# A change to a kernel

A Trainium2 kernel in Tile for eight cores. Each change is traced through the code before it is run; then its result is given, and at the end why.

## The inputs

From the reference program:

~~~python
D_MODEL = 1024
BATCH = 1
SEQ = 512
DEPTH = 1
ATTN_HEADS = 8
ATTN_HEAD_DIM = 64
ATTN_WIDTH = ATTN_HEADS * ATTN_HEAD_DIM
HGRN_HEADS = 8
HGRN_HEAD_DIM = 64
HGRN_WIDTH = HGRN_HEADS * HGRN_HEAD_DIM
MIX_WIDTH = ATTN_WIDTH + HGRN_WIDTH
IN_SIZES = (ATTN_WIDTH, ATTN_WIDTH, ATTN_WIDTH, HGRN_WIDTH, HGRN_WIDTH, HGRN_WIDTH, HGRN_WIDTH)
IN_WIDTH = sum(IN_SIZES)
MOBA_BLOCK = 256
MOBA_TOPK = 3
Q_BLOCK = 64
HGRN_CHUNK = 64
N_BUCKETS = 32
MAX_DISTANCE = 128
N_GROUPS = 4
EXPERTS_PER_GROUP = 4
N_EXPERTS = N_GROUPS * EXPERTS_PER_GROUP
EXPERT_TOPK = 2
D_EXPERT = 512
LN_EPS = 1e-5
RMS_EPS = 1e-6
DEEPNORM_ALPHA = (2.0 * DEPTH) ** 0.25
DEEPNORM_BETA = (8.0 * DEPTH) ** -0.25
kernel_name = 'hybrid_moba_hgrn2_hiermoe_deepnorm'
_drawn_inputs = setup_float32
def setup_float32(seed: int = 0) -> dict:
    key = jax.random.key(0)
    ks = jax.random.split(key, 20)
    f32 = jnp.float32
    nrm = lambda k, shape: jax.random.normal(k, shape, f32)
    beta = DEEPNORM_BETA
    col_scale = jnp.concatenate([jnp.full((s,), sc, f32) for s, sc in
                                 zip(IN_SIZES, (1.0, 1.0, beta, 1.0, 1.0, beta, 1.0))])
    return {
        'x': nrm(ks[0], (BATCH, SEQ, D_MODEL)),
        'w_in': nrm(ks[1], (DEPTH, D_MODEL, IN_WIDTH)) * D_MODEL ** -0.5 * col_scale,
        't5_bias': nrm(ks[2], (N_BUCKETS, ATTN_HEADS)) * 0.5,
        'hgrn_lb_logits': nrm(ks[3], (DEPTH + 1, HGRN_WIDTH)) * 0.5,
        'hgrn_norm_w': 1.0 + 0.01 * nrm(ks[4], (DEPTH, HGRN_WIDTH)),
        'w_o': nrm(ks[5], (DEPTH, MIX_WIDTH, D_MODEL)) * MIX_WIDTH ** -0.5 * beta,
        'ln1_g': 1.0 + 0.01 * nrm(ks[6], (DEPTH, D_MODEL)),
        'ln1_b': 0.01 * nrm(ks[7], (DEPTH, D_MODEL)),
        'w_group': nrm(ks[8], (DEPTH, D_MODEL, N_GROUPS)) * D_MODEL ** -0.5,
        'b_group': 0.01 * nrm(ks[9], (DEPTH, N_GROUPS)),
        'w_expert': nrm(ks[10], (DEPTH, N_GROUPS, D_MODEL, EXPERTS_PER_GROUP)) * D_MODEL ** -0.5,
        'b_expert': 0.01 * nrm(ks[11], (DEPTH, N_GROUPS, EXPERTS_PER_GROUP)),
        'w_gate': nrm(ks[12], (DEPTH, N_EXPERTS, D_MODEL, D_EXPERT)) * D_MODEL ** -0.5,
        'w_up': nrm(ks[13], (DEPTH, N_EXPERTS, D_MODEL, D_EXPERT)) * D_MODEL ** -0.5,
        'w_down': nrm(ks[14], (DEPTH, N_EXPERTS, D_EXPERT, D_MODEL)) * D_EXPERT ** -0.5 * beta,
        'ln2_g': 1.0 + 0.01 * nrm(ks[15], (DEPTH, D_MODEL)),
        'ln2_b': 0.01 * nrm(ks[16], (DEPTH, D_MODEL)),
    }
def setup_float32(seed=0):
    import zlib
    import numpy as np
    out = dict(_drawn_inputs(seed))
    spreads = {}
    factors = {'t5_bias': 3.17,
     'hgrn_lb_logits': 2.69,
     'hgrn_norm_w': 8.0,
     'ln1_g': 4.435,
     'ln1_b': 4.144,
     'b_group': 8.0,
     'b_expert': 8.0,
     'ln2_g': 5.722,
     'ln2_b': 5.715}
    for name, (base, spread) in spreads.items():
        noise = np.random.default_rng([zlib.crc32(name.encode()), seed]).standard_normal(out[name].shape)
        drawn = base * np.exp(spread * noise) if base else spread * noise
        out[name] = jnp.asarray(drawn.astype(out[name].dtype))
    for name, factor in factors.items():
        out[name] = (out[name] * factor).astype(out[name].dtype)
    return out
def setup_inputs():
    return {k: jnp.asarray(v).astype(jnp.bfloat16) for k, v in setup_float32(0).items()}
~~~

## The kernel

This version passes the check below. Parts that the changes do not touch are left out, as marked.

~~~python
import math
import numpy as np
import ml_dtypes
from contextlib import ExitStack
from concourse import mybir
import concourse.bass as bass
BF = mybir.dt.bfloat16
F16 = mybir.dt.float16
F32 = mybir.dt.float32
U8 = mybir.dt.uint8
ACT = mybir.ActivationFunctionType
ALU = mybir.AluOpType
AX = mybir.AxisListType
ALPHA = 2.0 ** 0.25
LN_EPS = 1e-5
RMS_EPS = 1e-6
GROUPS = [list(range(8))]
C8 = ("core_a", "core_b", "hbm")
def input_shard_spec():
    return {
        "t5_bias": (None, C8),
        "hgrn_lb_logits": (None, C8),
        "hgrn_norm_w": (None, C8),
        "w_gate": (None, C8, None, None),
        "w_up": (None, C8, None, None),
        "w_down": (None, C8, None, None),
    }
def _buckets(n):
    n = np.maximum(n, 0)
    nf = np.maximum(n, 1).astype(np.float32)
    large = 16 + (np.log(nf / np.float32(16)) / np.float32(math.log(8.0)) * np.float32(16)).astype(np.int32)
    return np.where(n < 16, n, np.minimum(large, 31))
def _consts():
    i = np.arange(128)
    r, c = i[:, None], i[None, :]
    cols = {}
    parts = []
    pos = 0
    def put(name, a):
        nonlocal pos
        cols[name] = (pos, pos + a.shape[1])
        parts.append(np.asarray(a, np.float32))
        pos += a.shape[1]
    def level(h):
        blk = (c // (2 * h)) * 2 * h
        ref = blk + h - 1
        return np.where(c > ref, (r > ref) & (r <= c), (r > c) & (r <= ref)) * 1.0
    put("ident", (r == c) * 1.0)
    mid = (c // 32) * 32 + 15
    diag = ((r > mid) & (r <= c)) * 1.0 - ((r > c) & (r <= mid)) * 1.0
# ... lines 51 to 54 left out
    put("ustrict", (r < c) * 1.0)
    put("iota", np.broadcast_to(c, (128, 128)) * 1.0)
    put("pair", (r % 64 == c % 64) / 1024.0)
    tt = np.zeros((128, 4, 64))
    for t in range(4):
        tt[:, t] = (np.arange(64)[None, :] == (r % 16) * 4 + t)
    put("blk64", (r // 64 == c // 64) / 64.0)
    put("sel", tt.reshape(128, 256))
    m = np.arange(640)
    dist = 511 - m
# ... lines 65 to 70 left out
    bf = ml_dtypes.bfloat16
    return cols, np.concatenate(parts, 1).astype(bf), oh.astype(bf), maskd
def kernel(tc, ins, outs):
    nc = tc.nc
# ... lines 75 to 78 left out
    rdram = nc.dram_tensor("rbias_scratch", [1, 640], BF)
    NOSYNC = mybir.DependencyInfo(mybir.DependencyClass.NoSync, mybir.DependencyReason.DATA)
    SYNC = mybir.DependencyInfo(mybir.DependencyClass.Sync, mybir.DependencyReason.DATA)
    with ExitStack() as st:
# ... lines 83 to 86 left out
        def T(shape, dt, name, tag=None):
            return sb.tile(shape, dt, name=name, tag=tag or name)
        cnt = [0]
        def PS(shape, dt=F32, pool="A"):
            cnt[0] += 1
            return pools[pool].tile(shape, dt, name="ps%s%d" % (pool, cnt[0]), tag="ps" + pool)
        mm = nc.tensor.matmul
        act = nc.scalar.activation
        V_, G_ = nc.vector, nc.gpsimd
        def tts(out, a, b, op, eng=V_):
            eng.tensor_tensor(out, a, b, op=op)
        def tsc(out, a, s1, op0, s2=None, op1=None, eng=V_):
            if op1 is None:
                eng.tensor_scalar(out, a, s1, None, op0=op0)
            else:
                eng.tensor_scalar(out, a, s1, s2, op0=op0, op1=op1)
        def stt(out, a, s, b, op0, op1, eng=V_, **kw):
            eng.scalar_tensor_tensor(out, a, s, b, op0=op0, op1=op1, **kw)
        nc.scalar.preload_act_table_set("natural_log_exp_and_others")
        cst = T([128, cnp.shape[1]], BF, "cst")
        cs = lambda n: cst[:, cols[n][0]:cols[n][1]]
        nc.scalar.dma_start(out=cst[:, 0:128], in_=ctab[:, 0:128])
        xs = T([128, 4, 1024], BF, "xs", "g0")
        xsrc = ins["x"][0].rearrange("(t p) d -> p t d", p=128)
        nc.scalar.dma_start(out=xs[:, 0, :], in_=xsrc[:, 0, :])
        nc.scalar.dma_start(out=xs[:, 1, :], in_=xsrc[:, 1, :])
# ... lines 113 to 117 left out
        V_.memset(warm[:], 0.0)
        nc.sync.dma_start(out=oh[:], in_=otab[:, :])
        nc.sync.dma_start(out=tb[0:32, :], in_=ins["t5_bias"][:, :])
        pid = nc.sync.partition_id()
        w = T([128, 8, 7, 64], BF, "w", "g2")
        wsrc = ins["w_in"][0].rearrange("(k p) (j h c) -> p k j h c", p=128, j=7, h=8)
        spq = [None]
        def SP(out, in_):
            d = nc.sync.dma_start(out=out, in_=in_)
            if spq[0] is not None:
                tc.add_manual_dep(d.ins, spq[0].ins.name, NOSYNC, reason="order")
            spq[0] = d
            return d
        def load_w(dst, src):
            SP(w[:, :, dst, :], wsrc[:, :, src, bass.ds(pid, 1), :].rearrange("p k h c -> p k (h c)"))
        AQ, AK, HQ, HF, HG, HI, AV = [slice(64 * i, 64 * i + 64) for i in range(7)]
# ... lines 134 to 141 left out
        prow = T([3, 128], BF, "prow")
        G_.dma_start(out=prow[0:2, :], in_=bass.AP(ins["hgrn_lb_logits"][:, :].tensor, 0, [[64, 2], [0, 2], [1, 64]]))
        G_.dma_start(out=prow[2:3, :], in_=bass.AP(ins["hgrn_norm_w"][:, :].tensor, 0, [[64, 1], [0, 2], [1, 64]]))
        lnr = T([16, 128], BF, "lnr")
        wrr = T([40, 128, 4], BF, "wrr")
        maskd = T([128, 2, 128], U8, "maskd")
        G_.dma_start(out=lnr[0:8, :], in_=ins["ln1_g"][0].rearrange("(c p) -> c p", p=128))
        G_.dma_start(out=lnr[8:16, :], in_=ins["ln1_b"][0].rearrange("(c p) -> c p", p=128))
        G_.dma_start(out=wrr[0:8], in_=ins["w_group"][0].rearrange("(c p) g -> c p g", p=128))
        G_.dma_start(out=wrr[8:40], in_=ins["w_expert"][0].rearrange("g (c p) e -> (g c) p e", p=128))
        G_.dma_start(out=maskd[:], in_=mtab[:, :, :])
        front = st.enter_context(ExitStack())
        front.enter_context(tc.manual_schedule(engines={mybir.EngineType.PE}))
        ident = cs("ident")
# ... lines 156 to 158 left out
        for _ in range(7):
# ... lines 160 to 175 left out
        wo = T([128, 8, 1024], BF, "wo")
# ... lines 177 to 186 left out
        lnb = T([128, 4, 512], BF, "lnb")
        for i, n in enumerate(("ln1_g", "ln1_b", "ln2_g", "ln2_b")):
            SP(lnb[:, i, :], bass.AP(ins[n][:, :].tensor, 0, [[512, 2], [0, 64], [1, 512]]))
        wg = T([128, 2, 8, 512], BF, "wg")
        wu = T([128, 2, 8, 512], BF, "wu")
        wd = T([128, 2, 4, 1024], BF, "wd")
        def load_e(tile, name, e):
            return SP(tile[:, e], ins[name][0, e].rearrange("(k p) f -> p k f", p=128))
        load_e(wg, "w_gate", 0)
# ... lines 196 to 217 left out
        psQ = PS([128, 256])
        def proj_feat(out, cs_):
            for k in range(8):
                for h in range(2):
                    mm(out[64 * h:64 * h + 64, :], lhsT=wv[:, k, cs_], rhs=xT[:, k, 256 * h:256 * h + 256], start=(k == 0), stop=(k == 7))
# ... lines 223 to 248 left out
        GW = T([128, 8, 20], F32, "GW")
        tts(GW[:], wrf[:], lnc[:, 0:8].unsqueeze(2).to_broadcast([128, 8, 20]), ALU.mult, eng=G_)
        GH = T([128, 8, 3, 20], F16, "GH")
# ... lines 252 to 266 left out
        psV = PS([128, 4, 128])
        def proj_v(t):
            for k in range(8):
                mm(psV[:, t, :], lhsT=xT[:, k, t * 128:(t + 1) * 128], rhs=wv[:, k, 320:448], start=(k == 0), stop=(k == 7))
# ... lines 271 to 283 left out
        D = [PS([128, 512]) for _ in range(2)]
# ... lines 285 to 295 left out
        def att_scores(i):
            n = 128 * (i + 1)
            ps = PS([128, 512], pool="B")
            mm(ps[:, 0:n], lhsT=aqT[:, 128 * i:128 * i + 128], rhs=akT[:, 0:n], start=True, stop=False)
            mm(ps[:, 0:n], lhsT=cs("flip"), rhs=wr[:, 512 - n:512], start=False, stop=True)
            nm = T([128, 1], F32, "nm%d" % i)
            V_.tensor_reduce(nm[:], ps[:, 0:n], axis=AX.X, op=ALU.max, negate=True)
            P = T([128, 512], BF, "P%d" % i)
            act(P[:, 0:n], ps[:, 0:n], ACT.Exp, bias=nm[:, 0:1], accum_out=rs[:, i:i + 1])
            V_.reciprocal(rs[:, 4 + i:5 + i], rs[:, i:i + 1])
            tsc(P[:, 0:n], P[:, 0:n], rs[:, 4 + i:5 + i], ALU.mult)
            Pt.append(P)
        PT = T([128, 4, 512], BF, "PT")
        def att_transpose(i):
            pt = PS([128, 4, 128], BF, "B")
            for j in range(i + 1):
                nc.tensor.transpose(pt[:, j, :], Pt[i][:, 128 * j:128 * j + 128], ident)
            V_.tensor_copy(PT[:, 0:i + 1, 128 * i:128 * i + 128], pt[:, 0:i + 1, :])
# ... lines 314 to 323 left out
        WGA = T([128, 8, 32], F16, "WGA")
        with tc.collective(replica_groups=GROUPS, shared_outs=[WGA[:]], sems=1) as cc:
            (rsem,) = cc.sems
            inc = cc.remote_dma_broadcast_einops(WGA[:], WGo[:], remote_sem=rsem, repeat="R p f -> S p R f")
            cc.wait_inc(rsem, inc, acquire=[WGA[:]])
        att_scores(1)
        V = T([128, 4, 64], F32, "V")
        Va = T([128, 4, 64], BF, "Va")
        E = T([128, 2, 512], F32, "E")
# ... lines 333 to 353 left out
        AA = T([128, 2, 3, 128], F32, "AA")
# ... lines 355 to 370 left out
        ones = T([128, 128], BF, "ones")
# ... lines 372 to 380 left out
        for u in range(2):
            mm(dq[64:128, u, :], lhsT=gT[:, u, 0, hi_], rhs=pre, start=True, stop=False)
            mm(dq[64:128, u, :], lhsT=gT[:, u, 1, hi_], rhs=pre, start=False, stop=(u == 0))
            if u == 1:
                mm(dq[64:128, u, :], lhsT=gT[:, 0, 0, hi_], rhs=ones[:], start=False, stop=False)
                mm(dq[64:128, u, :], lhsT=gT[:, 0, 1, hi_], rhs=ones[:], start=False, stop=True)
        kt = T([128, 2, 64], F32, "kt")
        tts(kt[:], gT[:, :, 0, lo_], gT[:, :, 1, lo_], ALU.add, eng=G_)
        act(kt[:], kt[:], ACT.Exp)
        tsc(kt[:], kt[:], -1.0, ALU.mult, 1.0, ALU.add, eng=G_)
        ekt = T([128, 2, 64], F32, "ekt")
        act(ekt[:], dk, ACT.Exp)
        eqh = T([128, 2, 128], F32, "eqh")
        act(eqh[64:128], dq[64:128], ACT.Exp)
        kht = T([128, 2, 128], F32, "kht")
        G_.memset(kht[:], 0.0)
        tts(kht[:, :, 64:128], kt[:], ekt[:], ALU.mult, eng=G_)
        qh = T([128, 2, 128], F32, "qh")
        tts(qh[64:128], qs[64:128], eqh[64:128], ALU.mult, eng=G_)
        psG = PS([128, 256])
        proj_feat(psG, HG)
        sg = T([128, 256], F32, "sgate")
        act(sg[:], psG[:], ACT.Exp, scale=-1.0)
        act(sg[:], sg[:], ACT.Ln, bias=1.0)
        act(sg[:], sg[:], ACT.Exp, scale=-1.0)
        att_transpose(0)
        for h in range(2):
            Ah = AA[:, h, 0:3:2, :]
            V_.copy_predicated(Ah, maskd[:], pa[h][:, 0:2, :])
            for b in range(2):
                act(Ah[64 * b:64 * b + 32, :, 64 * b + 32:64 * b + 64], pa[h][64 * b:64 * b + 32, 2:4, 64 * b + 32:64 * b + 64], ACT.Copy)
            act(Ah[0:64, :, 64:128], pb[h][0:64, 0:2, 64:128], ACT.Copy)
            act(AA[:, h, 1, :], pb[h][:, 2, :], ACT.Copy)
        pidp = G_.partition_id()
        xmy = T([128, 8, 64], BF, "xmy")
        G_.tensor_copy(xmy[:], xT[:].rearrange("p k (s q) -> p k s q", s=8)[:, :, bass.ds(pidp, 1), :].rearrange("p k s q -> p k (s q)"))
        onesh = T([128, 64], F16, "onesh")
        G_.memset(onesh[:], 1.0)
        pgw = PS([64, 100], pool="C")
        for k in range(8):
            mm(pgw[:, 0:60], lhsT=onesh[:], rhs=GH[:, k].rearrange("p i e -> p (i e)"), start=(k == 0), stop=(k == 7))
# ... lines 422 to 425 left out
        ngws = T([64, 20], F32, "ngws")
        tts(ngws[:], gx[:, 0:20], gx[:, 20:40], ALU.add, eng=G_)
        tsc(ngws[:], ngws[:], -1.0, ALU.mult, eng=G_)
        bws = T([64, 20], F32, "bws")
        tts(bws[:], gx[:, 40:60], brb[:], ALU.add, eng=G_)
        lgx = T([64, 20], F32, "lgx")
        tts(lgx[:], gx[:, 60:80], gx[:, 80:100], ALU.add, eng=G_)
        tsc(lgx[:], lgx[:], ALPHA, ALU.mult, eng=G_)
        def keep_warm(n, rhs, pool="B"):
            p = PS([128, 512], pool=pool)
            for _ in range(n):
                mm(p[:, 0:rhs.shape[-1]], lhsT=warm[:, 0:128], rhs=rhs, start=True, stop=True)
        pairf = T([128, 128], F32, "pairf")
        G_.tensor_copy(pairf[:], cs("pair"))
        att_scores(2)
        att_transpose(1)
# ... lines 442 to 445 left out
        S0 = T([128, 64], F32, "S0")
        act(S0[64:128, :], pS0[64:128, :], ACT.Copy)
        po = PS([128, 256])
        for h in range(2):
            mm(po[hs[h], :], lhsT=V[:, 2 * h, :], rhs=AA[:, h, 0:2].rearrange("p b t -> p (b t)"), start=True, stop=False)
        for h in range(2):
            mm(po[hs[h], 128:256], lhsT=V[:, 2 * h + 1, :], rhs=AA[:, h, 2], start=False, stop=(h == 0))
        mm(po[64:128, :], lhsT=S0[64:128, :], rhs=qh[64:128].rearrange("p u t -> p (u t)"), start=False, stop=True)
        sq = T([128, 256], BF, "sq")
        act(sq[:], po[:], ACT.Square)
        ow = T([128, 256], F32, "ow")
        stt(ow[:], po[:], nwc, sg[:], ALU.mult, ALU.mult)
        att_transpose(2)
        pss = PS([128, 256])
        mm(pss[:], lhsT=cs("blk64"), rhs=sq[:], start=True, stop=True)
        epsr = T([128, 2], F32, "epsr")
        G_.memset(epsr[:, 0:1], RMS_EPS)
        G_.memset(epsr[:, 1:2], LN_EPS)
        epsc = epsr[:, 1:2]
        ri = T([128, 256], F32, "ri")
        act(ri[:], pss[:], ACT.Ln, bias=epsr[:, 0:1])
        act(ri[:], ri[:], ACT.Exp, scale=-0.5)
        FT = T([128, 512], F16, "FT")
        tts(FT[64:128, 256:512], ow[hi_, :], ri[hi_, :], ALU.mult, eng=G_)
        tts(FT[64:128, 0:256], ow[lo_, :], ri[lo_, :], ALU.mult)
        att_transpose(3)
        paT = PS([64, 512], pool="C")
        for i in range(4):
            for j in range(i + 1):
                mm(paT[:, 128 * i:128 * i + 128], lhsT=Va[:, j, :], rhs=PT[:, j, 128 * i:128 * i + 128], start=(j == 0), stop=(j == i))
        act(FT[0:64, :], paT[:], ACT.Copy)
        keep_warm(9, warm[:])
        RX = T([128, 8, 64], F16, "RX")
        with tc.collective(replica_groups=GROUPS, shared_outs=[RX[:]], sems=1) as cc:
            (rsem,) = cc.sems
            inc = cc.remote_dma_broadcast_einops(RX[:], FT[:].rearrange("p (s f) -> p s f", s=8), remote_sem=rsem, rearrange="R p S f -> S p R f")
            tr1 = cc.last_trigger
            cc.wait_inc(rsem, inc, acquire=[RX[:]])
        d = load_e(wu, "w_up", 0)
        tc.add_manual_dep(d.ins, tr1.ins.name, SYNC, reason="hold")
        pl = PS([64, 20])
# ... lines 487 to 489 left out
        for h in range(8):
            for b in range(2):
                mm(pm[64 * b:64 * b + 64, :], lhsT=RX[:, h, :], rhs=wo[:, h, 512 * b:512 * b + 512], start=(h == 0), stop=(h == 7))
        def residual_stats(z, x, p, name):
            sq_ = T([128, 512], F32, name + "q", "sqz")
            s_ = T([128, 4], F32, name + "s")
            for b in range(2):
                sl = slice(256 * b, 256 * b + 256)
                stt(z[:, sl], x[:, sl], ALPHA, p[:, sl], ALU.mult, ALU.add, accum_out=s_[:, 2 * b:2 * b + 1])
                act(sq_[:, sl], z[:, sl], ACT.Square, accum_out=s_[:, 2 * b + 1:2 * b + 2])
            pst = PS([128, 2])
            for b in range(2):
                mm(pst[:], lhsT=pairf[:], rhs=s_[:, 2 * b:2 * b + 2], start=(b == 0), stop=(b == 1))
            a = T([128, 5], F32, name + "a")
            V_.tensor_copy(a[:, 0:2], pst[:])
            stt(a[:, 2:3], a[:, 0:1], a[:, 0:1], a[:, 1:2], ALU.mult, ALU.subtract)
            act(a[:, 3:4], a[:, 2:3], ACT.Ln, bias=epsc, scale=-1.0)
            act(a[:, 3:4], a[:, 3:4], ACT.Exp, scale=-0.5)
            stt(a[:, 4:5], a[:, 0:1], -1.0, a[:, 3:4], ALU.mult, ALU.mult)
            return a[:, 0:1], a[:, 3:4], a[:, 4:5]
        z = T([128, 512], F32, "z")
        lg = T([64, 20], F32, "lg")
        tts(lg[:], pl[:], lgx[:], ALU.add)
        mean, rstd, nmr = residual_stats(z, xo_, pm, "l1")
        stt(lg[:], ngws[:], mean[0:64], lg[:], ALU.mult, ALU.add)
        stt(lg[:], lg[:], rstd[0:64], bws[:], ALU.mult, ALU.add)
        sm = T([64, 16], F32, "sm")
        V_.tensor_reduce(sm[:, 0:1], lg[:, 0:4], axis=AX.X, op=ALU.max)
        gm = T([64, 4], F32, "gm")
        tsc(gm[:], lg[:, 0:4], sm[:, 0:1], ALU.subtract)
        ge = T([64, 4], F32, "ge")
        act(ge[:], gm[:], ACT.Exp, accum_out=sm[:, 1:2])
        pen = T([64, 4], F32, "pen")
        tsc(pen[:], gm[:], 0.0, ALU.is_lt, -1e30, ALU.mult)
        el = T([64, 16], F32, "el")
        tts(el[:].rearrange("p (g e) -> p g e", g=4), lg[:, 4:20].rearrange("p (g e) -> p g e", g=4), pen[:].unsqueeze(2).to_broadcast([64, 4, 4]), ALU.add)
        m8 = T([64, 8], F32, "m8")
        V_.max(m8[:], el[:])
        ed = T([64, 17], F32, "ed")
        tsc(ed[:, 0:16], el[:], m8[:, 0:1], ALU.subtract)
        tts(ed[:, 16:17], m8[:, 1:2], m8[:, 0:1], ALU.subtract)
        ee = T([64, 17], F32, "ee")
        le = act(ee[:], ed[:], ACT.Exp)
        tsc(sm[:, 3:4], ee[:, 16:17], 1.0, ALU.add, sm[:, 1:2], ALU.mult)
        V_.reciprocal(sm[:, 4:5], sm[:, 3:4])
        comb = T([64, 16], F32, "comb")
        tsc(comb[:], el[:], m8[:, 1:2], ALU.is_ge, sm[:, 4:5], ALU.mult)
        tts(comb[:], comb[:], ee[:, 0:16], ALU.mult)
        x1 = T([128, 512], F32, "x1")
        x1bs = [T([128, 256], BF, "x1b%d" % i) for i in range(2)]
        x1t = T([128, 512], F32, "x1t")
        CA = T([128, 4, 16], F32, "CA")
        XA = T([128, 4, 1024], BF, "XA")
        qa, qb = slice(0, 256), slice(256, 512)
        act(x1t[:, qa], z[:, qa], ACT.Identity, scale=rstd, bias=nmr)
        tts(x1t[:, qa], x1t[:, qa], lnb[:, 0, qa], ALU.mult)
        tts(x1bs[0][:], x1t[:, qa], lnb[:, 1, qa], ALU.add)
        la = act(x1t[:, qb], z[:, qb], ACT.Identity, scale=rstd, bias=nmr)
        tts(x1t[:, qb], x1t[:, qb], lnb[:, 0, qb], ALU.mult, eng=G_)
        tts(x1bs[1][:], x1t[:, qb], lnb[:, 1, qb], ALU.add, eng=G_)
        keep_warm(12, x1bs[0][:])
        with tc.collective(replica_groups=GROUPS, shared_outs=[CA[:], XA[:]], sems=3) as cc:
            r0, r1, r2 = cc.sems
            for r, q in ((r1, 0), (r2, 1)):
                i1 = 0
                for b in range(2):
                    o = 512 * b + 256 * q
                    i1 += cc.remote_dma_broadcast_einops(
                        XA[:, :, o:o + 256], x1bs[q][64 * b:64 * b + 64, :].rearrange_multi_partition("(p t) f -> p t f", t=4), remote_sem=r,
                        repeat="R p t f -> S (R p) t f")
            tr2 = cc.last_trigger
            i0 = cc.remote_dma_broadcast_einops(
                CA[:], comb[:].rearrange_multi_partition("(p t) f -> p t f", t=4), remote_sem=r0,
                repeat="R p t f -> S (R p) t f")
            cc.wait_inc(r0, i0, acquire=[CA[:]])
            cm = T([128, 4, 2], F32, "cm")
            G_.tensor_copy(cm[:], CA[:].rearrange("p t (s e) -> p t s e", e=2)[:, :, bass.ds(pidp, 1), :].rearrange("p t s e -> p t (s e)"))
            cc.wait_inc(r1, i1, acquire=[XA[:, :, 0:256], XA[:, :, 512:768]])
            cc.wait_inc(r2, i1, acquire=[XA[:, :, 256:512], XA[:, :, 768:1024]])
        for tile, n, e in ((wg, "w_gate", 1), (wu, "w_up", 1), (wd, "w_down", 0), (wd, "w_down", 1)):
            d = load_e(tile, n, e)
            tc.add_manual_dep(d.ins, tr2.ins.name, SYNC, reason="hold")
        tl = nc.scalar.preload_act_table_set("silu_and_others")
        for i in (la, le):
            tc.add_manual_dep(tl.ins, i.ins.name, NOSYNC, reason="table")
        tts(x1[:, qa], x1t[:, qa], lnb[:, 1, qa], ALU.add, eng=G_)
        tts(x1[:, qb], x1t[:, qb], lnb[:, 1, qb], ALU.add, eng=G_)
        mk = T([128, 4, 2], BF, "mk")
        tsc(mk[:], cm[:], 0.0, ALU.is_gt)
        pp_ = PS([128, 4, 2])
        ppf = pp_[:].rearrange("p t e -> p (t e)")
        mkf = mk[:].rearrange("p t e -> p (t e)")
        mm(ppf, lhsT=cs("ustrict"), rhs=mkf, start=True, stop=False, skip_group_check=True)
        for dd in range(1, 4):
            mm(ppf[:, 2 * dd:8], lhsT=ones[:], rhs=mkf[:, 0:8 - 2 * dd], start=False, stop=(dd == 3), skip_group_check=True)
        po_ = T([128, 8], F32, "po_")
        tsc(po_[:], mkf, -10000.0, ALU.mult, 10000.0, ALU.add)
        tts(po_[:], po_[:], ppf, ALU.add)
        Pm = T([128, 4, 2, 128], BF, "Pm")
        Pw = T([128, 4, 2, 128], BF, "Pw")
        cmf = cm[:].rearrange("p t e -> p (t e)")
        for t in range(4):
            for e in range(2):
                j = 2 * t + e
                tsc(Pm[:, t, e, :], cs("iota"), po_[:, j:j + 1], ALU.is_equal, eng=(G_ if j >= 6 else V_))
        for t in range(4):
            for e in range(2):
                j = 2 * t + e
                tsc(Pw[:, t, e, :], cs("iota"), po_[:, j:j + 1], ALU.is_equal, cmf[:, j:j + 1], ALU.mult)
        xg = T([128, 8, 256], BF, "xg")
        for i2, c2 in enumerate((0, 2, 1, 3)):
            p = PS([128, 2, 256], pool="B")
            for cc_ in range(2):
                c = 2 * c2 + cc_
                for t in range(4):
                    mm(p[:, cc_, :], lhsT=XA[:, t, 128 * c:128 * c + 128], rhs=Pm[:, t].rearrange("p e s -> p (e s)"), start=(t == 0), stop=(t == 3))
            if i2 % 2 == 0:
                V_.tensor_copy(xg[:, 2 * c2:2 * c2 + 2, :], p[:])
            else:
                act(xg[:, 2 * c2:2 * c2 + 2, :], p[:], ACT.Copy)
        PTs = T([128, 2, 512], BF, "PTs")
        for e in range(2):
            p = PS([128, 512], BF, "C")
            for t in range(4):
                nc.tensor.transpose(p[:, 128 * t:128 * t + 128], Pw[:, t, e, :], ident)
            act(PTs[:, e, :], p[:], ACT.Copy)
        hT = []
        for e in range(2):
            pg = PS([128, 4, 128])
            pu = PS([128, 4, 128])
            for m in range(4):
                for k in range(8):
                    mm(pg[:, m, :], lhsT=wg[:, e, k, 128 * m:128 * m + 128], rhs=xg[:, k, 128 * e:128 * e + 128], start=(k == 0), stop=(k == 7))
            for m in range(4):
                for k in range(8):
                    mm(pu[:, m, :], lhsT=wu[:, e, k, 128 * m:128 * m + 128], rhs=xg[:, k, 128 * e:128 * e + 128], start=(k == 0), stop=(k == 7))
            sg = T([128, 4, 128], F32, "sg%d" % e)
            lsl = act(sg[:], pg[:], ACT.Silu)
            h_ = T([128, 4, 128], BF, "hT%d" % e)
            tts(h_[:], sg[:], pu[:], ALU.mult)
            hT.append(h_)
        tl = nc.scalar.preload_act_table_set("natural_log_exp_and_others")
        tc.add_manual_dep(tl.ins, lsl.ins.name, NOSYNC, reason="table")
        ysl = T([128, 2, 1024], BF, "ysl")
        yt = T([128, 4, 1024], BF, "yt", "g0")
        YR = T([128, 4, 1024], BF, "YR")
        for b in range(2):
            sl = slice(512 * b, 512 * b + 512)
            for e in range(2):
                py = PS([128, 512], pool="B")
                for m in range(4):
                    mm(py[:], lhsT=hT[e][:, m, :], rhs=wd[:, e, m, sl], start=(m == 0), stop=(m == 3))
                if e == 0:
                    V_.tensor_copy(ysl[:, e, sl], py[:])
                else:
                    act(ysl[:, e, sl], py[:], ACT.Copy)
        for t in range(4):
            for b in range(2):
                sl = slice(512 * b, 512 * b + 512)
                p = PS([128, 512])
                for e in range(2):
                    mm(p[:], lhsT=PTs[:, e, 128 * t:128 * t + 128], rhs=ysl[:, e, sl], start=(e == 0), stop=(e == 1))
                if b == 0:
                    V_.tensor_copy(yt[:, t, sl], p[:])
                else:
                    act(yt[:, t, sl], p[:], ACT.Copy)
        with tc.collective(replica_groups=GROUPS, shared_outs=[YR[:]], sems=4) as cc:
            for t in range(4):
                i1 = cc.remote_dma_broadcast_einops(YR[:, t, :], yt[:, t, :], remote_sem=cc.sems[t],
                                                    rearrange="R (S q) f -> S (R q) f")
            for t in range(4):
                cc.wait_inc(cc.sems[t], i1, acquire=[YR[:, t, :]])
        pys = PS([128, 512])
        sel = cs("sel").rearrange("p (t o) -> p t o", t=4)
        for t in range(4):
            for b in range(2):
                mm(pys[64 * b:64 * b + 64, :], lhsT=sel[:, t, :], rhs=YR[:, t, 512 * b:512 * b + 512], start=(t == 0), stop=(t == 3))
        z2 = T([128, 512], F32, "z2", "z")
        _, rstd2, nmr2 = residual_stats(z2, x1, pys, "l2")
        xo = T([128, 512], BF, "xo")
        tsc(z2[:, qa], z2[:, qa], rstd2, ALU.mult, nmr2, ALU.add)
        tts(z2[:, qa], z2[:, qa], lnb[:, 2, qa], ALU.mult)
        tts(xo[:, qa], z2[:, qa], lnb[:, 3, qa], ALU.add)
        act(z2[:, qb], z2[:, qb], ACT.Identity, scale=rstd2, bias=nmr2)
        tts(z2[:, qb], z2[:, qb], lnb[:, 2, qb], ALU.mult, eng=G_)
        tts(xo[:, qb], z2[:, qb], lnb[:, 3, qb], ALU.add)
        front.close()
        XO = T([128, 4, 1024], BF, "XO", "g1")
        osrc = outs[0][0].rearrange("(p t) d -> p t d", p=128)
        with tc.collective(replica_groups=GROUPS, shared_outs=[XO[:]], sems=2) as cc:
            for b in range(2):
                i1 = cc.remote_dma_broadcast_einops(
                    XO[:, :, 512 * b:512 * b + 512], xo[64 * b:64 * b + 64, :].rearrange_multi_partition("(p t) f -> p t f", t=4), remote_sem=cc.sems[b],
                    repeat="R p t f -> S (R p) t f")
            for b in range(2):
                cc.wait_inc(cc.sems[b], i1, acquire=[XO[:, :, 512 * b:512 * b + 512]])
        for b in range(2):
            eng = nc.sync if b == 0 else nc.scalar
            eng.dma_start(out=osrc[:, :, 512 * b:512 * b + 512], in_=XO[:, :, 512 * b:512 * b + 512])
~~~

## The check

Each version is built for the chip and then run in the instruction-level simulator with its race detector on. The run must end, and the outputs must be finite and agree with the reference within bounds. A version can fail by a data race, a semaphore race, a deadlock, NaN or inf, wrong values, a read of memory that it has not written, or a refusal by the build. The simulator fills memory that was never written with NaN and refuses most reads of bytes that still belong to an earlier tile. Tile gives a tile its slot at its first write; tiles of one tag take their slots in the order in which the code first writes them, while other ready work may be reordered; a deadlock over slots is found when the kernel is built.

## Change 1, to the kernel above

~~~diff
--- before.py
+++ after.py
@@ -14,6 +14,9 @@
 ALPHA = 2.0 ** 0.25
 LN_EPS = 1e-5
 RMS_EPS = 1e-6
+CAP = 112
+LIMIT = CAP
+SLOW = 128
 GROUPS = [list(range(8))]
 C8 = ("core_a", "core_b", "hbm")
 def input_shard_spec():
@@ -514,27 +517,24 @@
         stt(lg[:], ngws[:], mean[0:64], lg[:], ALU.mult, ALU.add)
         stt(lg[:], lg[:], rstd[0:64], bws[:], ALU.mult, ALU.add)
         sm = T([64, 16], F32, "sm")
-        V_.tensor_reduce(sm[:, 0:1], lg[:, 0:4], axis=AX.X, op=ALU.max)
-        gm = T([64, 4], F32, "gm")
-        tsc(gm[:], lg[:, 0:4], sm[:, 0:1], ALU.subtract)
+        V_.tensor_reduce(sm[:, 0:1], lg[:, 0:4], axis=AX.X, op=ALU.max, negate=True)
+        pen = T([64, 4], F32, "pen")
+        tsc(pen[:], lg[:, 0:4], sm[:, 0:1], ALU.add, 0.0, ALU.is_lt)
         ge = T([64, 4], F32, "ge")
-        act(ge[:], gm[:], ACT.Exp, accum_out=sm[:, 1:2])
-        pen = T([64, 4], F32, "pen")
-        tsc(pen[:], gm[:], 0.0, ALU.is_lt, -1e30, ALU.mult)
+        act(ge[:], lg[:, 0:4], ACT.Exp, bias=sm[:, 0:1], accum_out=sm[:, 1:2])
         el = T([64, 16], F32, "el")
-        tts(el[:].rearrange("p (g e) -> p g e", g=4), lg[:, 4:20].rearrange("p (g e) -> p g e", g=4), pen[:].unsqueeze(2).to_broadcast([64, 4, 4]), ALU.add)
+        g44 = lambda a: a.rearrange("p (g e) -> p g e", g=4)
+        stt(g44(el[:]), pen[:].unsqueeze(2).to_broadcast([64, 4, 4]), -1e30, g44(lg[:, 4:20]), ALU.mult, ALU.add)
         m8 = T([64, 8], F32, "m8")
         V_.max(m8[:], el[:])
-        ed = T([64, 17], F32, "ed")
-        tsc(ed[:, 0:16], el[:], m8[:, 0:1], ALU.subtract)
-        tts(ed[:, 16:17], m8[:, 1:2], m8[:, 0:1], ALU.subtract)
-        ee = T([64, 17], F32, "ee")
-        le = act(ee[:], ed[:], ACT.Exp)
-        tsc(sm[:, 3:4], ee[:, 16:17], 1.0, ALU.add, sm[:, 1:2], ALU.mult)
-        V_.reciprocal(sm[:, 4:5], sm[:, 3:4])
+        tsc(sm[:, 2:3], m8[:, 0:1], -1.0, ALU.mult)
+        ee = T([64, 16], F32, "ee")
+        le = act(ee[:], el[:], ACT.Exp, bias=sm[:, 2:3])
+        num = T([64, 16], F32, "num")
+        stt(num[:], el[:], m8[:, 1:2], ee[:], ALU.is_ge, ALU.mult, accum_out=sm[:, 3:4])
+        tts(sm[:, 4:5], sm[:, 3:4], sm[:, 1:2], ALU.mult)
         comb = T([64, 16], F32, "comb")
-        tsc(comb[:], el[:], m8[:, 1:2], ALU.is_ge, sm[:, 4:5], ALU.mult)
-        tts(comb[:], comb[:], ee[:, 0:16], ALU.mult)
+        tsc(comb[:], num[:], sm[:, 4:5], ALU.divide, eng=G_)
         x1 = T([128, 512], F32, "x1")
         x1bs = [T([128, 256], BF, "x1b%d" % i) for i in range(2)]
         x1t = T([128, 512], F32, "x1t")
@@ -550,17 +550,20 @@
         keep_warm(12, x1bs[0][:])
         with tc.collective(replica_groups=GROUPS, shared_outs=[CA[:], XA[:]], sems=3) as cc:
             r0, r1, r2 = cc.sems
-            for r, q in ((r1, 0), (r2, 1)):
+            def send_x(r, q):
                 i1 = 0
                 for b in range(2):
                     o = 512 * b + 256 * q
                     i1 += cc.remote_dma_broadcast_einops(
                         XA[:, :, o:o + 256], x1bs[q][64 * b:64 * b + 64, :].rearrange_multi_partition("(p t) f -> p t f", t=4), remote_sem=r,
                         repeat="R p t f -> S (R p) t f")
-            tr2 = cc.last_trigger
+                return i1
+            i1 = send_x(r1, 0)
             i0 = cc.remote_dma_broadcast_einops(
                 CA[:], comb[:].rearrange_multi_partition("(p t) f -> p t f", t=4), remote_sem=r0,
                 repeat="R p t f -> S (R p) t f")
+            send_x(r2, 1)
+            tr2 = cc.last_trigger
             cc.wait_inc(r0, i0, acquire=[CA[:]])
             cm = T([128, 4, 2], F32, "cm")
             G_.tensor_copy(cm[:], CA[:].rearrange("p t (s e) -> p t s e", e=2)[:, :, bass.ds(pidp, 1), :].rearrange("p t s e -> p t (s e)"))
@@ -574,6 +577,8 @@
             tc.add_manual_dep(tl.ins, i.ins.name, NOSYNC, reason="table")
         tts(x1[:, qa], x1t[:, qa], lnb[:, 1, qa], ALU.add, eng=G_)
         tts(x1[:, qb], x1t[:, qb], lnb[:, 1, qb], ALU.add, eng=G_)
+        mka = T([128, 4, 16], BF, "mka")
+        tsc(mka[:], CA[:], 0.0, ALU.is_gt, eng=G_)
         mk = T([128, 4, 2], BF, "mk")
         tsc(mk[:], cm[:], 0.0, ALU.is_gt)
         pp_ = PS([128, 4, 2])
@@ -582,107 +587,161 @@
         mm(ppf, lhsT=cs("ustrict"), rhs=mkf, start=True, stop=False, skip_group_check=True)
         for dd in range(1, 4):
             mm(ppf[:, 2 * dd:8], lhsT=ones[:], rhs=mkf[:, 0:8 - 2 * dd], start=False, stop=(dd == 3), skip_group_check=True)
+        pc = PS([1, 16], pool="C")
+        for t in range(4):
+            mm(pc[:], lhsT=ones[:, 0:1], rhs=mka[:, t, :], start=(t == 0), stop=(t == 3))
+        nmax = T([1, 1], mybir.dt.int32, "nmax")
         po_ = T([128, 8], F32, "po_")
         tsc(po_[:], mkf, -10000.0, ALU.mult, 10000.0, ALU.add)
         tts(po_[:], po_[:], ppf, ALU.add)
-        Pm = T([128, 4, 2, 128], BF, "Pm")
-        Pw = T([128, 4, 2, 128], BF, "Pw")
         cmf = cm[:].rearrange("p t e -> p (t e)")
-        for t in range(4):
+        def one_hots(out, n, po, weighted, engs):
+            for t in range(4):
+                for e in range(2):
+                    j = 2 * t + e
+                    io = cs("iota")[:, 0:n]
+                    if weighted:
+                        tsc(out[:, t, e, :], io, po[:, j:j + 1], ALU.is_equal, cmf[:, j:j + 1], ALU.mult, eng=engs[j])
+                    else:
+                        tsc(out[:, t, e, :], io, po[:, j:j + 1], ALU.is_equal, eng=engs[j])
+        def gather(xg, Pm, n):
+            for i2, c2 in enumerate((0, 2, 1, 3)):
+                p = PS([128, 2, 2 * n], pool="B")
+                for cc_ in range(2):
+                    c = 2 * c2 + cc_
+                    for t in range(4):
+                        mm(p[:, cc_, :], lhsT=XA[:, t, 128 * c:128 * c + 128], rhs=Pm[:, t].rearrange("p e s -> p (e s)"), start=(t == 0), stop=(t == 3))
+                if i2 % 2 == 0:
+                    V_.tensor_copy(xg[:, 2 * c2:2 * c2 + 2, :], p[:])
+                else:
+                    act(xg[:, 2 * c2:2 * c2 + 2, :], p[:], ACT.Copy)
+        def slot_weights(Pw, n, name):
+            PTs = T([n, 2, 512], BF, name)
             for e in range(2):
-                j = 2 * t + e
-                tsc(Pm[:, t, e, :], cs("iota"), po_[:, j:j + 1], ALU.is_equal, eng=(G_ if j >= 6 else V_))
-        for t in range(4):
-            for e in range(2):
-                j = 2 * t + e
-                tsc(Pw[:, t, e, :], cs("iota"), po_[:, j:j + 1], ALU.is_equal, cmf[:, j:j + 1], ALU.mult)
-        xg = T([128, 8, 256], BF, "xg")
-        for i2, c2 in enumerate((0, 2, 1, 3)):
-            p = PS([128, 2, 256], pool="B")
-            for cc_ in range(2):
-                c = 2 * c2 + cc_
+                p = PS([128, 512], BF, "C")
                 for t in range(4):
-                    mm(p[:, cc_, :], lhsT=XA[:, t, 128 * c:128 * c + 128], rhs=Pm[:, t].rearrange("p e s -> p (e s)"), start=(t == 0), stop=(t == 3))
-            if i2 % 2 == 0:
-                V_.tensor_copy(xg[:, 2 * c2:2 * c2 + 2, :], p[:])
-            else:
-                act(xg[:, 2 * c2:2 * c2 + 2, :], p[:], ACT.Copy)
-        PTs = T([128, 2, 512], BF, "PTs")
-        for e in range(2):
-            p = PS([128, 512], BF, "C")
-            for t in range(4):
-                nc.tensor.transpose(p[:, 128 * t:128 * t + 128], Pw[:, t, e, :], ident)
-            act(PTs[:, e, :], p[:], ACT.Copy)
-        hT = []
-        for e in range(2):
-            pg = PS([128, 4, 128])
-            pu = PS([128, 4, 128])
-            for m in range(4):
-                for k in range(8):
-                    mm(pg[:, m, :], lhsT=wg[:, e, k, 128 * m:128 * m + 128], rhs=xg[:, k, 128 * e:128 * e + 128], start=(k == 0), stop=(k == 7))
-            for m in range(4):
-                for k in range(8):
-                    mm(pu[:, m, :], lhsT=wu[:, e, k, 128 * m:128 * m + 128], rhs=xg[:, k, 128 * e:128 * e + 128], start=(k == 0), stop=(k == 7))
-            sg = T([128, 4, 128], F32, "sg%d" % e)
+                    nc.tensor.transpose(p[0:n, 128 * t:128 * t + 128], Pw[:, t, e, :], ident)
+                act(PTs[:, e, :], p[0:n, :], ACT.Copy)
+            return PTs
+        def gate_up(xg, n, e, name):
+            pg = PS([128, 4, n])
+            pu = PS([128, 4, n])
+            for out, wt in ((pg, wg), (pu, wu)):
+                for m in range(4):
+                    for i, k in enumerate((0, 1, 4, 5, 2, 3, 6, 7)):
+                        mm(out[:, m, :], lhsT=wt[:, e, k, 128 * m:128 * m + 128], rhs=xg[:, k, n * e:n * e + n], start=(i == 0), stop=(i == 7))
+            sg = T([128, 4, n], F32, name + "g")
             lsl = act(sg[:], pg[:], ACT.Silu)
-            h_ = T([128, 4, 128], BF, "hT%d" % e)
+            h_ = T([128, 4, n], BF, name)
             tts(h_[:], sg[:], pu[:], ALU.mult)
-            hT.append(h_)
-        tl = nc.scalar.preload_act_table_set("natural_log_exp_and_others")
-        tc.add_manual_dep(tl.ins, lsl.ins.name, NOSYNC, reason="table")
-        ysl = T([128, 2, 1024], BF, "ysl")
+            return h_, lsl
+        def down(hT, n, ysl):
+            for b in range(2):
+                sl = slice(512 * b, 512 * b + 512)
+                for e in range(2):
+                    py = PS([128, 512], pool="B")
+                    for m in range(4):
+                        mm(py[0:n, :], lhsT=hT[e][:, m, :], rhs=wd[:, e, m, sl], start=(m == 0), stop=(m == 3))
+                    if e == 0:
+                        V_.tensor_copy(ysl[:, e, sl], py[0:n, :])
+                    else:
+                        act(ysl[:, e, sl], py[0:n, :], ACT.Copy)
+        Pm = T([128, 4, 2, CAP], BF, "Pm")
+        one_hots(Pm, CAP, po_, False, [V_] * 6 + [G_] * 2)
+        V_.tensor_reduce(nmax[:], pc[:], axis=AX.X, op=ALU.max)
+        xg = T([128, 8, 2 * CAP], BF, "xg", "g2")
+        gather(xg, Pm, CAP)
+        front.close()
+        nval = nc.values_load(nmax[:], min_val=0, max_val=512)
         yt = T([128, 4, 1024], BF, "yt", "g0")
         YR = T([128, 4, 1024], BF, "YR")
-        for b in range(2):
-            sl = slice(512 * b, 512 * b + 512)
+        def fast():
+            Pw = T([128, 4, 2, CAP], BF, "Pw")
+            one_hots(Pw, CAP, po_, True, [V_] * 8)
+            hT = []
             for e in range(2):
-                py = PS([128, 512], pool="B")
-                for m in range(4):
-                    mm(py[:], lhsT=hT[e][:, m, :], rhs=wd[:, e, m, sl], start=(m == 0), stop=(m == 3))
+                h_, lsl = gate_up(xg, CAP, e, "hT%d" % e)
+                hT.append(h_)
                 if e == 0:
-                    V_.tensor_copy(ysl[:, e, sl], py[:])
-                else:
-                    act(ysl[:, e, sl], py[:], ACT.Copy)
-        for t in range(4):
+                    PTs = slot_weights(Pw, CAP, "PTs")
+            tl = nc.scalar.preload_act_table_set("natural_log_exp_and_others")
+            tc.add_manual_dep(tl.ins, lsl.ins.name, NOSYNC, reason="table")
+            ysl = T([CAP, 2, 1024], BF, "ysl")
+            down(hT, CAP, ysl)
+            for t in range(4):
+                for b in range(2):
+                    sl = slice(512 * b, 512 * b + 512)
+                    p = PS([128, 512])
+                    for e in range(2):
+                        mm(p[:], lhsT=PTs[:, e, 128 * t:128 * t + 128], rhs=ysl[:, e, sl], start=(e == 0), stop=(e == 1))
+                    if b == 0:
+                        V_.tensor_copy(yt[:, t, sl], p[:])
+                    else:
+                        act(yt[:, t, sl], p[:], ACT.Copy)
+            finish()
+        def slow():
+            n = SLOW
+            buf = T([128, 4096], BF, "slowbuf", "wo")
+            Pm2 = buf[:, 0:8 * n].rearrange("p (t e s) -> p t e s", t=4, e=2)
+            Pw2 = buf[:, 1024:1024 + 8 * n].rearrange("p (t e s) -> p t e s", t=4, e=2)
+            xg2 = buf[:, 2048:2048 + 16 * n].rearrange("p (c s) -> p c s", c=8)
+            for i in range(4):
+                one_hots(Pm2, n, po_, False, [V_] * 8)
+                one_hots(Pw2, n, po_, True, [V_] * 8)
+                gather(xg2, Pm2, n)
+                PTs = slot_weights(Pw2, n, "PTs")
+                hT = [gate_up(xg2, n, e, "hT%d" % e)[0] for e in range(2)]
+                ysl = T([n, 2, 1024], BF, "ysl")
+                down(hT, n, ysl)
+                for t in range(4):
+                    for b in range(2):
+                        sl = slice(512 * b, 512 * b + 512)
+                        p = PS([128, 512])
+                        for e in range(2):
+                            mm(p[:], lhsT=PTs[:, e, 128 * t:128 * t + 128], rhs=ysl[:, e, sl], start=(e == 0), stop=(e == 1))
+                        if i == 0:
+                            V_.tensor_copy(yt[:, t, sl], p[:])
+                        else:
+                            tts(yt[:, t, sl], yt[:, t, sl], p[:], ALU.add)
+                if i < 3:
+                    tsc(po_[:], po_[:], -float(n), ALU.add)
+            finish()
+        def finish():
+            with tc.collective(replica_groups=GROUPS, shared_outs=[YR[:]], sems=4) as cc:
+                for t in range(4):
+                    i1 = cc.remote_dma_broadcast_einops(YR[:, t, :], yt[:, t, :], remote_sem=cc.sems[t],
+                                                        rearrange="R (S q) f -> S (R q) f")
+                for t in range(4):
+                    cc.wait_inc(cc.sems[t], i1, acquire=[YR[:, t, :]])
+            pys = PS([128, 512])
+            sel = cs("sel").rearrange("p (t o) -> p t o", t=4)
+            for t in range(4):
+                for b in range(2):
+                    mm(pys[64 * b:64 * b + 64, :], lhsT=sel[:, t, :], rhs=YR[:, t, 512 * b:512 * b + 512], start=(t == 0), stop=(t == 3))
+            z2 = T([128, 512], F32, "z2", "z")
+            _, rstd2, nmr2 = residual_stats(z2, x1, pys, "l2")
+            xo = T([128, 512], BF, "xo")
+            tsc(z2[:, qa], z2[:, qa], rstd2, ALU.mult, nmr2, ALU.add)
+            tts(z2[:, qa], z2[:, qa], lnb[:, 2, qa], ALU.mult)
+            tts(xo[:, qa], z2[:, qa], lnb[:, 3, qa], ALU.add)
+            act(z2[:, qb], z2[:, qb], ACT.Identity, scale=rstd2, bias=nmr2)
+            tts(z2[:, qb], z2[:, qb], lnb[:, 2, qb], ALU.mult, eng=G_)
+            tts(xo[:, qb], z2[:, qb], lnb[:, 3, qb], ALU.add)
+            XO = T([128, 4, 1024], BF, "XO", "g1")
+            osrc = outs[0][0].rearrange("(p t) d -> p t d", p=128)
+            with tc.collective(replica_groups=GROUPS, shared_outs=[XO[:]], sems=2) as cc:
+                for b in range(2):
+                    i1 = cc.remote_dma_broadcast_einops(
+                        XO[:, :, 512 * b:512 * b + 512], xo[64 * b:64 * b + 64, :].rearrange_multi_partition("(p t) f -> p t f", t=4), remote_sem=cc.sems[b],
+                        repeat="R p t f -> S (R p) t f")
+                for b in range(2):
+                    cc.wait_inc(cc.sems[b], i1, acquire=[XO[:, :, 512 * b:512 * b + 512]])
             for b in range(2):
-                sl = slice(512 * b, 512 * b + 512)
-                p = PS([128, 512])
-                for e in range(2):
-                    mm(p[:], lhsT=PTs[:, e, 128 * t:128 * t + 128], rhs=ysl[:, e, sl], start=(e == 0), stop=(e == 1))
-                if b == 0:
-                    V_.tensor_copy(yt[:, t, sl], p[:])
-                else:
-                    act(yt[:, t, sl], p[:], ACT.Copy)
-        with tc.collective(replica_groups=GROUPS, shared_outs=[YR[:]], sems=4) as cc:
-            for t in range(4):
-                i1 = cc.remote_dma_broadcast_einops(YR[:, t, :], yt[:, t, :], remote_sem=cc.sems[t],
-                                                    rearrange="R (S q) f -> S (R q) f")
-            for t in range(4):
-                cc.wait_inc(cc.sems[t], i1, acquire=[YR[:, t, :]])
-        pys = PS([128, 512])
-        sel = cs("sel").rearrange("p (t o) -> p t o", t=4)
-        for t in range(4):
-            for b in range(2):
-                mm(pys[64 * b:64 * b + 64, :], lhsT=sel[:, t, :], rhs=YR[:, t, 512 * b:512 * b + 512], start=(t == 0), stop=(t == 3))
-        z2 = T([128, 512], F32, "z2", "z")
-        _, rstd2, nmr2 = residual_stats(z2, x1, pys, "l2")
-        xo = T([128, 512], BF, "xo")
-        tsc(z2[:, qa], z2[:, qa], rstd2, ALU.mult, nmr2, ALU.add)
-        tts(z2[:, qa], z2[:, qa], lnb[:, 2, qa], ALU.mult)
-        tts(xo[:, qa], z2[:, qa], lnb[:, 3, qa], ALU.add)
-        act(z2[:, qb], z2[:, qb], ACT.Identity, scale=rstd2, bias=nmr2)
-        tts(z2[:, qb], z2[:, qb], lnb[:, 2, qb], ALU.mult, eng=G_)
-        tts(xo[:, qb], z2[:, qb], lnb[:, 3, qb], ALU.add)
-        front.close()
-        XO = T([128, 4, 1024], BF, "XO", "g1")
-        osrc = outs[0][0].rearrange("(p t) d -> p t d", p=128)
-        with tc.collective(replica_groups=GROUPS, shared_outs=[XO[:]], sems=2) as cc:
-            for b in range(2):
-                i1 = cc.remote_dma_broadcast_einops(
-                    XO[:, :, 512 * b:512 * b + 512], xo[64 * b:64 * b + 64, :].rearrange_multi_partition("(p t) f -> p t f", t=4), remote_sem=cc.sems[b],
-                    repeat="R p t f -> S (R p) t f")
-            for b in range(2):
-                cc.wait_inc(cc.sems[b], i1, acquire=[XO[:, :, 512 * b:512 * b + 512]])
-        for b in range(2):
-            eng = nc.sync if b == 0 else nc.scalar
-            eng.dma_start(out=osrc[:, :, 512 * b:512 * b + 512], in_=XO[:, :, 512 * b:512 * b + 512])
+                eng = nc.sync if b == 0 else nc.scalar
+                eng.dma_start(out=osrc[:, :, 512 * b:512 * b + 512], in_=XO[:, :, 512 * b:512 * b + 512])
+        with tc.If(nval > LIMIT) as cmp:
+            with tc.manual_schedule(engines={mybir.EngineType.PE}):
+                slow()
+        with cmp.Else():
+            with tc.manual_schedule(engines={mybir.EngineType.PE}):
+                fast()
~~~

### Trace

1. Hunks in order.
 - Constants: `CAP = 112`, `LIMIT = CAP`, `SLOW = 128`.
 - Routing: `sm[:, 0:1]` now holds the negated maximum; `gm` and `ed` go; `pen` is a 0/1 flag; `ee` shrinks to 16 columns; `num` is new; `comb` comes from a divide on GpSimd.
 - Collective: the order becomes x half 0, comb, x half 1; `tr2` is the last trigger.
 - Count: `mka` (BF16), `pc` [1,16] in PSUM pool C, `nmax` int32.
 - Expert part: functions with slot width n; `xg` takes tag g2; `front.close()` moves up; `values_load`, then `If`/`Else` with `slow` (buffer on tag "wo") and `fast`; both call `finish`.

2. Routing values. `tensor_reduce(..., negate=True)` gives -max, and `tsc(pen[:], lg, sm[:, 0:1], ALU.add, 0.0, ALU.is_lt)` gives 0 for the best group (x + (-x) is exactly 0) and 1 for the others. `stt(... pen, -1e30, lg, mult, add)` then gives lg for the best group, because 0·(-1e30) is a zero, and about -1e30 elsewhere. This matches the old `el`. `act(ge, lg, Exp, bias=sm[:, 0:1])` computes exp(lg - max), and its accumulator goes to column 1, which is disjoint from the bias column.

3. Weights. `sm[:, 2:3]` is -m8[0], and `ee` = exp(el - m8[0]): 1 for the best, r for the second, 0 for the -1e30 entries. `num` = (el >= m8[1])·ee keeps {1, r}. Does `accum_out` form a sum when op1 is `mult`? In `residual_stats` the same call with op1 `add` serves as a sum, which cannot tell a fixed sum from a reduction by op1. A product would contain a zero and lead to 0/0 in `comb`. The Trainium skill does not say for this instruction. Read as a sum, column 3 is 1 + r, column 4 is (1 + r)·Σge, and `comb` equals the old value. This stays a residual doubt.

4. Engine of the divide: `num`, `sm` and `comb` are SBUF tiles, so GpSimd may touch them. Tile orders the Vector writes before the GpSimd read, and `comb` before its send.

5. Collective order. `send_x` returns the sum of two increments, and `i1` from the first call also serves the wait on `r2`. Both calls issue two broadcasts of equal shape ([64,256] source), so the counts match. `r0`, `r1` and `r2` are separate semaphores, so no increment can meet another's wait. `x1bs[1]` is written by GpSimd before the block. `tr2` is later than before, so the held weight loads start later; nothing in the block waits on those weights, so no cycle arises.

6. Count. `mka` is 1 where CA > 0, read after `cc.wait_inc(r0, i0, acquire=[CA[:]])`. Four matmuls with `ones[:, 0:1]` accumulate 16 counts into `pc`: start at t=0, stop at t=3, one group in one bank. Counts up to 512 are exact in fp32. `ones` is already read by earlier matmuls. `V_.tensor_reduce(nmax, pc, max)` writes int32 into SBUF; integers below 2^24 convert exactly. Could a top-2 weight underflow to 0 and drop out? `mk` uses the same `is_gt` on the same data, so the count bounds the real slots. CA holds all 512 tokens on every core, so all eight cores take the same branch, and the collectives inside the branches pair up.

7. Branch coverage. nval <= 112: positions 0..111 match `iota[:, 0:112]`. Above it, `slow` runs i = 0..3, each trip subtracting 128 from `po_` after its use (`if i < 3`), covering 0..511. Unselected tokens start near 10000 and stay above 9600, so they never match. At i=0 `yt` is written, at i=1..3 added to; the first read follows the first write.

8. Shapes at n=112. `Pm[:, t]` flattens to 224 columns; `p` is [128,2,224] fp32 = 1792 B, inside a 2 KiB bank. `pg` and `pu` are 4·112·4 = 1792 B. For n=128 both are 2048 B, exactly one bank. The groups in one bank are consecutive, each stopped before the next `start`, so the next clear of bits does no harm. Transposes write `p[0:112, ...]` from a [128,112] input; `act` reads only `p[0:n, :]`. `py[0:n, :]` is written and read alike; `PTs` and `ysl` both have 112 partitions, so the contraction is over 112 and no unwritten row enters.

9. k order (0,1,4,5,2,3,6,7) against gather order c2 = 0,2,1,3: xg rows 0,1 then 4,5 then 2,3 then 6,7. All eight k are visited once; start is at i=0, stop at i=7.

10. Shared slots. `xg` follows `w` in g2: 1792 elements against 3584. The last printed readers of that data, `proj_feat(psG, HG)` and the value projections, precede the gather, though the definition of `wv` is left out. `slowbuf` (4096) follows `wo` (8192), last read by the `pm` matmuls, which are long finished. Its views 0:1024, 1024:2048, 2048:4096 are disjoint and fill it. Later trips overwrite Pm2 and Pw2 after their PE reads; Tile tracks those. `yt` on g0 is first written in whichever branch runs. `XO` on g1 is made once per branch, and the first is released by its own output DMA inside its branch.

11. PSUM order. `pc` sits in pool C before the tiles of `slot_weights`, and its only reader, the `nmax` reduce, waits on nothing later on PE. In `fast`, PE order is gate/up 0, weight transposes, gate/up 1, down; each waits on Vector or Scalar work whose inputs are already issued. No cycle shows.

12. Tables: `fast` keeps the preload after the second Silu. `slow` has none, yet its `finish` uses Ln and Exp; the Trainium skill says the back end puts a load before each activation that needs one. Space: `xg` gives up 4096 B per partition of its own, while `mka` and `num` add 192 B.

13. Weighing: no certain fault was found. The riskiest new access is the `num` accumulator into `sm[:, 3:4]`, a doubt that step 3 leaves open; next come tiles first written inside a branch, ordered by Tile. The version is expected to pass, with NaN or a builder refusal over the branches as the main remaining risks.

Verdict before the run: it passes the check (chance of passing: 72 in 100).

### Result

The version was refused by the build.

~~~text
AssertionError: tensor_scalar on nc.gpsimd: op0=divide and op1=bypass must each be one of bypass, add, subtract, mult, max, min, is_equal, is_gt, is_ge, is_le, is_lt, the Pool engine's TENSOR_SCALAR op set (neuron-cc: NCC_IXCG966 "Instruction engine check failed (Pool)"; a bit-vector op pair is a Vector-engine-only form there, NCC_IBIR766). not_equal and the bit-vector ops run on nc.vector.tensor_scalar; divide, pow, mod and abs_max on neither engine's tensor_scalar
~~~

## Trying a fix

The message refuses a `tensor_scalar` on `nc.gpsimd` with `op0=divide` and `op1=bypass`. The only printed divide is `tsc(comb[:], num[:], sm[:, 4:5], ALU.divide, eng=G_)`, which change 1 added; `tsc` passes it on with no second operation. Step 4 asked only whether GpSimd may touch the three tiles, not whether its `tensor_scalar` has the operation. Moving the line to `V_` would not help, since the message gives divide to neither engine's `tensor_scalar`. A repair must supply the quotient `num` / `sm[:, 4:5]` with permitted operations: `V_.reciprocal` on the [64,1] denominator, as the unchanged kernel did, then a multiply on GpSimd. The other printed `eng=G_` calls of `tsc`, with `is_gt`, `is_equal`, `mult` and `add`, are inside the listed set.

~~~diff
--- before.py
+++ after.py
@@ -535,5 +535,6 @@
         tts(sm[:, 4:5], sm[:, 3:4], sm[:, 1:2], ALU.mult)
         comb = T([64, 16], F32, "comb")
-        tsc(comb[:], num[:], sm[:, 4:5], ALU.divide, eng=G_)
+        V_.reciprocal(sm[:, 5:6], sm[:, 4:5])
+        tsc(comb[:], num[:], sm[:, 5:6], ALU.mult, eng=G_)
         x1 = T([128, 512], F32, "x1")
         x1bs = [T([128, 256], BF, "x1b%d" % i) for i in range(2)]
~~~

Both operations already occur in the printed kernel, and `mult` is in the listed GpSimd set. Column 5 of `sm` is unused and the tile has 16, so no space is added, and Tile orders the reciprocal before the multiply. The result differs from a quotient by rounding only. The build stopped early, so later faults may be hidden: the accumulator under `mult`, `values_load`, slots first written in a branch, or collectives inside the arms. Chance of passing: 73 in 100.

The patched version passed the check.

The pass confirms that dividing by way of `V_.reciprocal` and a multiply clears the refusal, and that no later fault fails this check; the patched version was not run on a chip. The patch cures the fault for the check. It gives up only the single-instruction quotient, keeps `comb` on GpSimd, and differs by rounding. Both arms were built, but the run does not show which arm of the `If` it took, so it does not prove the values of both. No other printed line needs the same repair.

## Why change 1 failed

The operator set of the engine's `tensor_scalar` decides the case, and the build's message is its source. Before the change, the weights were divided by `V_.reciprocal(sm[:, 4:5], sm[:, 3:4])` and scaled with `ALU.mult`, so no printed line asked for a quotient in one instruction.

On a chip. The build refuses this version, so no program exists and nothing reaches a chip.

The trace in hindsight. Step 4 went wrong: "`num`, `sm` and `comb` are SBUF tiles, so GpSimd may touch them" settles the memory only, and the operator was assumed.

The printed code gave a warning. Before the change, the attention softmax and the routing weights both took a reciprocal and then multiplied, and no printed call used `ALU.divide`. The full rule needs the message.

Step 3's doubt about `accum_out` with op1 `mult` is settled for this check. The patched version keeps that `stt` line, and with a product the zero in column 3 would have led to NaN in `comb`, yet the outputs agreed with the reference.

To carry over. When a change puts a new ALU operator into a `tensor_scalar`, check the operator against that engine's own set as well as the operands' memory; by the message, divide is in neither the Pool nor the Vector set.
